# RWKV and LRU sequence mixer followed by a routed mixture-of-experts layer

A Trainium2 kernel in Tile, and a series of changes to it. Each change is traced through the code, then its result is given.

The kernel keeps a normalised input as an F32R high and low part in SBUF, and `load_split` streams weights through `raw`, `wh` and `wl` so that three TensorE matmuls per slice accumulate each projection in PSUM. `rwkv` walks eight channel pairs with three token groups each: `prep` builds a group's tiles, `merge16` its inverse `Qf`, `chain` carries the state `H` through four chunks, and `post` normalises a pair and stores it to `ya_d`. `prep` runs two groups ahead of `chain`, so group tiles in `r2` have up to three buffers, while most scratch tiles in `r1` and most PSUM tags have one. Semaphores are generated from tracked reads and writes, and a tile whose tag has no free slot waits at its first write until an older tile of its tag has been released. Later stages merge the branches, project, route tokens to experts and combine the expert outputs.

## The inputs

The reference program's inputs, by name, type and shape:

~~~text
x: float32 [1, 512, 1024]
c: float32 [1, 1024]
ctx: float32 [1, 256, 1024]
c_ctx: float32 [1024]
w_mod: float32 [1, 1024, 6144]
b_mod: float32 [1, 6144]
norm_g: float32 [1, 4, 1024]
w_in: float32 [1, 1024, 7584]
shift_mu: float32 [1, 2, 3488]
rw_w0: float32 [1, 2, 1024]
rw_w_up: float32 [1, 2, 64, 1024]
rw_a0: float32 [1, 2, 1024]
rw_a_up: float32 [1, 2, 64, 1024]
rw_g_up: float32 [1, 160, 1024]
rw_k_k: float32 [1, 1024]
rw_k_a: float32 [1, 1024]
rw_r_k: float32 [1, 16, 64]
rw_lnx: float32 [1, 2, 1024]
lru_conv_w: float32 [1, 4, 1024]
lru_conv_b: float32 [1, 1024]
lru_gate_w: float32 [1, 2, 2, 16, 64, 64]
lru_gate_b: float32 [1, 2, 2, 16, 64]
lru_l: float32 [1, 2, 1024]
w_branch_a: float32 [1, 1024, 1024]
w_branch_b: float32 [1, 1024, 1024]
w_out: float32 [1, 1024, 1024]
router_w: float32 [1, 1024, 64]
router_b: float32 [1, 64]
ex_w_gu: float32 [1, 64, 1024, 512]
ex_w_down: float32 [1, 64, 256, 1024]
sh_w_gu: float32 [1, 1024, 512]
sh_w_down: float32 [1, 256, 1024]
~~~

## The kernel

This version passes the check below. Parts that the changes do not touch are left out, as marked.

~~~python
import math
from contextlib import ExitStack
import concourse.bass as bass
import concourse.tile as tile
from concourse import mybir
F32 = mybir.dt.float32
F32R = mybir.dt.float32r
BF = mybir.dt.bfloat16
I32 = mybir.dt.int32
AF = mybir.ActivationFunctionType
ALU = mybir.AluOpType
AX = mybir.AxisListType
PSUM = bass.MemoryType.PSUM
DRAM = bass.MemoryType.DRAM
D = 1024
KC = 8
SEQ = 512
CTX = 256
TOK = SEQ + CTX
OFF_R, OFF_K, OFF_V, OFF_WD, OFF_AD, OFF_GD = 0, 1024, 2048, 3072, 3200, 3328
RWKV_COLS = 3488
NE = 64
TOPK = 6
TOPK_GROUPS = 4
FF = 256
ROUTED_SCALE = 2.5
NSTAT = 2
NBIG = 24
NBUF = 3
HP_CHAIN = 10000
OFF_LX = 3488
OFF_LG = 4512
OFF_GATE = 5536
KAPPA = math.exp(-0.5)
EPS = 1e-6
LNX_EPS = 64e-5
LAT = slice(CTX, TOK)
ROWS = {}
_r = 0
for _n, _k in (("c", 8), ("c_ctx", 8), ("b_mod", 48), ("norm_g", 32), ("lru_l", 16), ("k_k", 8), ("k_a", 8),
# ... lines 41 to 44 left out
def body(tc, A, out, dbg=None, upto=99, lab=lambda s: None):
    nc = tc.nc
    V, S, G, T = nc.vector, nc.scalar, nc.gpsimd, nc.tensor
    dma = nc.sync.dma_start
    es = ExitStack()
    def dump(name, ap):
        if dbg and name in dbg:
            dma(dbg[name], ap)
    cp = es.enter_context(tc.tile_pool(name="consts", bufs=1))
    ps = {}
    def psum_phase(name, **bufs):
        if "es" in ps:
            ps["es"].close()
        if name is None:
            return
        ps["es"] = ExitStack()
        ps["pool"] = ps["es"].enter_context(tc.tile_pool(name=name, bufs=1, space=PSUM))
        ps["bufs"] = bufs
    def pst(tag, shape=(128, 2, 512)):
        return ps["pool"].tile(list(shape), F32, name=f"ps_{tag}", tag=tag, bufs=ps["bufs"][tag])
    psum_phase("psA", z=4)
    drp = es.enter_context(tc.tile_pool(name="drp", bufs=1, space=DRAM))
    lab("const")
    ident = cp.tile([128, 128], F32, name="ident")
    ones = cp.tile([128, 128], F32, name="bones")
    mask = cp.tile([128, 128], F32, name="mask")
    offd = cp.tile([128, 64], F32, name="offd")
    PT = cp.tile([128, 3, 128], F32, name="PT")
    cst = cp.tile([128, 4], F32, name="cst")
# ... lines 74 to 76 left out
    def prm(name, i, n=1, p=128):
        r = ROWS[name] + i
        return PT.rearrange("p a b -> p (a b)")[:p, r:r + n]
    with tc.tile_pool(name="init", bufs=1) as ip:
        jp = ip.tile([128, 128], F32, name="jp")
        G.iota(jp, pattern=[[1, 128]], base=0, channel_multiplier=-1, allow_small_or_imprecise_dtypes=True)
        V.tensor_scalar(ident, jp, 0.0, None, op0=ALU.is_equal)
        jm = ip.tile([128, 128], F32, name="jm")
# ... lines 85 to 92 left out
        cb = ip.tile([128, 64], F32, name="cb")
        G.iota(cb.rearrange("p (a b) -> p a b", b=16), pattern=[[16, 4], [0, 16]], base=0, channel_multiplier=0,
               allow_small_or_imprecise_dtypes=True)
        pm = ip.tile([128, 64], F32, name="pm")
        V.tensor_sub(pm, cb, jm[:, 0:64])
        cl = ip.tile([128, 64], F32, name="cl")
# ... lines 99 to 101 left out
        rows = ip.tile([128, 3, 128], F32, name="rows")
        V.memset(rows[:, 1, :], 0.0)
        V.memset(rows[:, 2, :], 0.0)
        def ld(name, src, n, i=0):
            r = ROWS[name] + i
            nc.scalar.dma_start(rows[r % 128:r % 128 + n, r // 128, :], src)
# ... lines 108 to 131 left out
        cT = ip.tile([128, 8, 32], F32, name="cT")
        V.memset(cT, 0.0)
        th = ip.tile([128, 16], F32, name="cth")
# ... lines 135 to 137 left out
        modT = cp.tile([128, 48, 2], F32, name="modT")
        def mod_round(r):
            pm_ = pst("z")
            for kc in range(KC):
                wm = wmp.tile([128, 2048], F32, name="wm")
# ... lines 143 to 146 left out
            ms = wmp.tile([128, 512], F32, name="ms")
# ... lines 148 to 154 left out
        with tc.tile_pool(name="wmp", bufs=2) as wmp:
# ... lines 156 to 158 left out
    G1 = cp.tile([128, 8, 2], F32, name="G1")
    V.scalar_tensor_tensor(G1, modT[:, 8:16, :], 1.0, prm("norm_g", 0, 8)[:, :, None].to_broadcast([128, 8, 2]),
                           op0=ALU.add, op1=ALU.mult)
    cmu = cp.tile([128, 28], F32, name="cmu")
# ... lines 163 to 166 left out
    xp = xps.enter_context(tc.tile_pool(name="xp", bufs=1))
    xh = xp.tile([128, KC, TOK], F32R, name="xh")
    xl = xp.tile([128, KC, TOK], F32R, name="xl")
    with tc.tile_pool(name="xin", bufs=1) as xi, tc.tile_pool(name="xin2", bufs=2) as xi2:
        xt = xi.tile([128, 6, D], F32, name="xt")
        dma(xt[:, 0:2, :], A["ctx"][0].rearrange("(t p) d -> p t d", p=128))
        dma(xt[:, 2:6, :], A["x"][0].rearrange("(t p) d -> p t d", p=128))
        sq = xi.tile([128, D], F32, name="sq")
        ss = xi.tile([128, 6], F32, name="ss")
# ... lines 176 to 181 left out
        for kc in range(KC):
            pz = pst("z")
            for t in range(6):
                o = pz[:, 0, 256 + 128 * t:384 + 128 * t] if t < 2 else pz[:, 1, 128 * (t - 2):128 * (t - 1)]
                T.transpose(o, xt[:, t, 128 * kc:128 * kc + 128], ident)
            xm = xi2.tile([128, TOK], F32, name="xm")
# ... lines 188 to 190 left out
            V.tensor_sub(xl[:, kc, :], xm, xh[:, kc, :])
            if dbg and "xm" in dbg:
                dma(dbg["xm"][:, kc, :], xm)
    wps = ExitStack()
    wp = wps.enter_context(tc.tile_pool(name="wp", bufs=2))
    def load_split(src, n=128):
        for kc in range(KC):
            if kc % 4 == 0:
                raw = wp.tile([128, 4, 128], F32, name="wraw", bufs=3)
                dma(raw[:, :, 0:n], src[512 * (kc // 4):512 * (kc // 4) + 512, :].rearrange("(k p) n -> p k n", p=128))
                wh = wp.tile([128, 4, 128], F32R, name="wh", bufs=2)
                wl = wp.tile([128, 4, 128], F32R, name="wl", bufs=2)
                S.activation(wh[:, :, 0:n], raw[:, :, 0:n], AF.Copy)
                V.tensor_sub(wl[:, :, 0:n], raw[:, :, 0:n], wh[:, :, 0:n])
            yield kc, wh[:, kc % 4, 0:n], wl[:, kc % 4, 0:n]
    def inproj(col, n=128, ctx=True, back="inproj-evac", zl=None, zc=None):
        lab(f'inproj:{col//128}')
        if zl is None:
            z = pst("z")
            zl, zc = z[:, 1, :], z[:, 0, 256:512]
        for kc, wh, wl in load_split(A["w_in"][0, :, col:col + n], n):
            for i, (w, x) in enumerate(((wh, xh), (wh, xl), (wl, xh))):
                st, sp = (kc == 0 and i == 0), (kc == KC - 1 and i == 2)
                T.matmul(zl[:n], w, x[:, kc, LAT], start=st, stop=sp)
                if ctx:
# ... lines 216 to 219 left out
    yb_d = drp.tile([KC, 128, SEQ], F32, name="yb_d")
    def softplus_neg_l(lp):
        l = prm("lru_l", 0, 16)
        u = lp.tile([128, 16], F32, name="spu")
        nl = lp.tile([128, 16], F32, name="spn")
# ... lines 225 to 227 left out
        s = lp.tile([128, 16], F32, name="sps")
# ... lines 229 to 231 left out
        s2 = lp.tile([128, 16], F32, name="sps2")
        V.tensor_mul(s2, s, s)
        p = lp.tile([128, 16], F32, name="spp")
# ... lines 235 to 240 left out
        sp = cp.tile([128, 16], F32, name="sp")
        V.scalar_tensor_tensor(sp, p, 2.0, nl, op0=ALU.mult, op1=ALU.add)
        return sp
    def seqview(t, d):
        c, l = t[:, 0:CTX], t[:, LAT]
        if d:
            c, l = c[:, ::-1], l[:, ::-1]
        return c, l.rearrange("p (c r) -> p r c", r=8)
    def lru():
        with tc.tile_pool(name="lru1", bufs=1) as l1, tc.tile_pool(name="lru2", bufs=1) as l2:
            sp = softplus_neg_l(l1)
            sp2 = l1.tile([128, 16], F32, name="sp2")
            V.tensor_scalar(sp2, sp, 2.0, None, op0=ALU.mult)
            spm4 = l1.tile([128, 16], F32, name="spm4")
            V.tensor_scalar(spm4, sp, -4.0, None, op0=ALU.mult)
            gb2 = l1.tile([128, 32], F32, name="gb2")
            V.tensor_scalar(gb2, prm("gate_b", 0, 32), 0.5, None, op0=ALU.mult)
            zx = l1.tile([128, 259 + 704], F32, name="zx")
# ... lines 259 to 261 left out
            for j in range(KC):
                gw = l2.tile([128, 4, 64], F32, name="gw", bufs=2)
# ... lines 264 to 268 left out
                xc = l2.tile([128, TOK], F32, name="xc")
# ... lines 270 to 279 left out
                for d in range(2):
                    tg = []
                    for g in range(2):
# ... lines 283 to 288 left out
                        t = l2.tile([128, TOK], F32, name=f"tg{g}")
# ... lines 290 to 293 left out
                    a0 = l2.tile([128, TOK], F32, name="a0")
                    S.activation(a0, t0, AF.Exp, scale=spm4[:, k:k + 1], bias=spm4[:, k:k + 1])
                    S.activation(t0, t0, AF.Tanh, scale=sp2[:, k:k + 1], bias=sp2[:, k:k + 1])
                    sq = l2.tile([128, TOK], F32, name="lsq")
# ... lines 298 to 301 left out
                    aq = l2.tile([128, TOK], F32, name="aq")
                    bq = l2.tile([128, TOK], F32, name="bq")
# ... lines 304 to 308 left out
                    hq = l2.tile([128, TOK], F32, name=f"hq{d}")
                    V.tensor_tensor_scan(hq, aq, bq, 0.0, op0=ALU.mult, op1=ALU.add)
                    hs.append(seqview(hq, d)[1])
                hsum = l2.tile([128, SEQ], F32, name="hsum")
# ... lines 313 to 316 left out
                q = l2.tile([128, SEQ], F32, name="gq")
# ... lines 318 to 322 left out
                yb = l2.tile([128, SEQ], F32, name="yb", bufs=2)
                V.scalar_tensor_tensor(yb, q, 0.5, hsum, op0=ALU.mult, op1=ALU.mult)
                dma(yb_d[j], yb)
                if dbg and "yb" in dbg:
                    dma(dbg["yb"][j], yb)
    ya_d = drp.tile([KC, 128, SEQ], F32, name="ya_d")
    def rwkv():
        psum_phase('psR', zl=2, zc=1, a=1, m=1, c=1, y=1)
        rs = ExitStack()
        r1 = rs.enter_context(tc.tile_pool(name="rw1", bufs=1))
        r2 = rs.enter_context(tc.tile_pool(name="rw2", bufs=2))
        dr2 = rs.enter_context(tc.tile_pool(name="rwd", bufs=2, space=DRAM))
        wdT = r1.tile([128, TOK], F32, name="wdT")
        adT = r1.tile([128, TOK], F32, name="adT")
        gdT = r1.tile([128, 2, SEQ], F32, name="gdT")
        rmask = r1.tile([128, 8, 64], BF, name="rmask")
        V.memset(rmask, 1.0)
        V.memset(rmask[:, :, 0:1], 0.0)
        hw0 = r1.tile([128, 32], F32, name="hw0")
        V.tensor_scalar(hw0, prm("w0", 0, 32), 0.5, None, op0=ALU.mult)
        hka = r1.tile([128, 8, 2], F32, name="hka")
        V.tensor_scalar(hka[:, :, 0], prm("k_a", 0, 8), 0.5, None, op0=ALU.mult)
        V.tensor_scalar(hka[:, :, 1], prm("k_a", 0, 8), -0.5, 1.0, op0=ALU.mult, op1=ALU.add)
        zp = r1.tile([128, 12, 66], F32, name="zp")
# ... lines 347 to 349 left out
        E = r1.tile([128, 8, 65], F32, name="E")
        V.memset(E[:, :, 0:1], 1.0)
        QL = r1.tile([64, 2, 16, 16], F32, name="QL")
        V.memset(QL[:, 1], 0.0)
        V.memset(QL[:, 1].rearrange("p a b -> p (a b)")[:, 0:256:17], 1.0)
        DD = r1.tile([128, 8, 2, 64], F32, name="DD")
        V.memset(DD, 0.0)
        def shifted(col, ti, dest, n=128, ctx=True):
            zl = pst("zl", (128, 512))
            zc = pst("zc", (128, 256)) if ctx else None
            inproj(col, n, ctx, zl=zl, zc=zc)
            zl = zl[:n]
            c0 = 0 if ctx else 4
            t3 = lambda ap: ap.rearrange("p (c t) -> p c t", t=64)
            S.activation(zp[:n, 4:12, 1:65], t3(zl), AF.Copy)
# ... lines 365 to 382 left out
        def rev(ap, d):
            return ap[:, ::-1] if d else ap
        def span(d, g):
            a = 256 * g if (g == 0 or d == 0) else 256 * (3 - g)
            return slice(a, a + 256)
        c3 = lambda ap: ap.rearrange("p (c t) -> p c t", t=64)
        def pair_vr(j, P):
            lab(f'pair_in:{j}')
            lw = r2.tile([128, 3, 128], F32, name="lw")
            lg = r2.tile([32, 128], F32, name="lg")
            cs = slice(128 * j, 128 * j + 128)
            dma(lw[:, 0, :], A["rw_w_up"][0].rearrange("d r c -> (d r) c")[:, cs])
            dma(lw[:, 1, :], A["rw_a_up"][0].rearrange("d r c -> (d r) c")[:, cs])
            dma(lw[:, 2, :], A["rw_g_up"][0, 0:128, cs])
            dma(lg, A["rw_g_up"][0, 128:160, cs])
            P["lw"], P["lg"] = lw, lg
            v = P["v"] = r2.tile([128, TOK], F32, name="zv")
            shifted(OFF_V + 128 * j, 16 + j, v)
            r = P["r"] = r2.tile([128, SEQ], F32, name="zr")
            shifted(OFF_R + 128 * j, j, r, ctx=False)
        def pair_k(j, P):
            k = P["k"] = r2.tile([128, TOK], F32, name="zk", bufs=1)
            shifted(OFF_K + 128 * j, 8 + j, k)
            lab(f'kk:{j}')
            kk = P["kk"] = r2.tile([128, TOK], F32, name="kk", bufs=1)
            sq = r1.tile([128, TOK], F32, name="ksq", tag="tmp")
# ... lines 409 to 413 left out
            rn = r1.tile([128, 6, 2], F32, name="rn")
            V.tensor_scalar(rn, z[:, 0, 0:12].rearrange("p (a b) -> p a b", b=2), 1e-24, None, op0=ALU.max)
            S.activation(rn, rn, AF.Sqrt)
            V.reciprocal(rn, rn)
            for t in range(6):
                o = z[:, 0, 256 + 128 * t:384 + 128 * t] if t < 2 else z[:, 1, 128 * (t - 2):128 * (t - 1)]
                for h in range(2):
                    T.matmul(o[64 * h:64 * h + 64], rn[:, t, h:h + 1].to_broadcast([128, 64]), ident, start=True, stop=True,
                             tile_position=(0, 64 * h))
            V.tensor_tensor(kk, kk, zflat(z), op=ALU.mult)
        def prep(j, g, P):
            lab(f'lora+elem:{j}.{g}')
            Gd = {}
            if g == 1:
                P["kds"] = r2.tile([128, SEQ], F32, name="kds")
            z = pst("a")
            for w, x in ((0, wdT), (1, adT)):
                for d in range(2):
                    q = slice(64 * d, 64 * d + 64)
                    T.matmul(z[:, d, 256 * w:256 * w + 256], P["lw"][q, w, :], x[q, span(d, g)], start=True, stop=True,
                             tile_position=(64 * d, 0))
            cum = r1.tile([128, 2, 256], F32, name="cum")
            tha = r1.tile([128, 2, 256], F32, name="tha")
            for w, o in ((0, cum), (1, tha)):
                for d in range(2):
# ... lines 439 to 446 left out
            Pc = Gd["P"] = r2.tile([128, 2, 4], F32, name="Pc", bufs=3)
            V.tensor_copy(Pc, E[:, :, 64].rearrange("p (d c) -> p d c", d=2))
            aE = r1.tile([128, 2, 256], F32, name="aE")
            V.scalar_tensor_tensor(aE, tha, 1.0, Ei, op0=ALU.add, op1=ALU.mult)
            V.tensor_scalar(tha, tha, hka[:, j, 0:1], hka[:, j, 1:2], op0=ALU.mult, op1=ALU.add)
            AR = Gd["AR"] = r2.tile([128, 2, 4, 128], F32, name="AR", bufs=3)
            BK = r2.tile([128, 2, 4, 3, 64], F32, name="BK", bufs=1)
            for d in range(2):
# ... lines 455 to 462 left out
                if g:
                    ls = slice(sl.start - 256, sl.stop - 256)
                    V.tensor_tensor(AR[:, d, :, 64:128], c3(rev(P["r"][:, ls], d)), E[:, 4 * d:4 * d + 4, 1:65], op=ALU.mult)
                    o = rev(P["kds"][:, ls], d)
                    if g == 1:
                        G.tensor_scalar(o, kd, 1.0, None, op0=ALU.mult)
                    else:
                        G.tensor_tensor(o, o, kd, op=ALU.add)
            lab(f'A-stage:{j}.{g}')
            W = 128 if g else 64
            AM = Gd["AM"] = r2.tile([128, 2, 4, 2, W], F32, name="AM", bufs=3)
# ... lines 474 to 486 left out
            BKt = Gd["BKt"] = r2.tile([128, 2, 2, 4, 64], F32, name="BKt", bufs=3)
            UV = Gd["UV"] = r2.tile([128, 2, 4, 2, 64], F32, name="UV", bufs=3)
# ... lines 489 to 495 left out
            vb = r1.tile([128, 256], F32, name="vb")
            G.tensor_scalar(vb, P["v"][:, span(1, g)][:, ::-1], 1.0, None, op0=ALU.mult)
            pt = pst("a", (128, 2, 4, 64))
            for d in range(2):
                vs = vb if d else P["v"][:, span(0, g)]
                for i in range(4):
                    for h in range(2):
# ... lines 503 to 508 left out
            Ao = Gd["Ao"] = r2.tile([128, 4, 2, 64], F32, name="Ao")
            Dg = dr2.tile([2, 4, 4, 2, 16, 16], F32, name="Dg")
# ... lines 511 to 516 left out
            L = r1.tile([64, 16, 16], F32, name="L")
# ... lines 518 to 520 left out
            tmp = r1.tile([64, 15 * 15], F32, name="ltmp")
# ... lines 522 to 527 left out
            Gd["Qg"] = Qg = dr2.tile([2, 4, 8, 2, 16, 16], F32, name="Qg")
            dma(Qg.rearrange("h b m x s c -> (h b m) (x s c)"), QL.rearrange("p x s c -> p (x s c)"))
            return Gd
        def merge16(j, g, Gd):
            lab(f'merge16:{j}.{g}')
            Ao, Qg = Gd["Ao"], Gd["Qg"]
            for h in range(2):
                for b in range(4):
                    q = slice(64 - 64 * h + 16 * b, 64 - 64 * h + 16 * b + 16)
                    dma(DD.rearrange("p m x c -> p (m x) c")[q, :, 16 * b:16 * b + 16],
                        Qg[h, b].rearrange("m x s c -> s (m x) c"))
            NT = r1.tile([128, 8, 64], F32, name="NT")
            Qf = Gd["Q"] = r2.tile([128, 8, 64], F32, name="Qf")
            def mm(lhs, rhs):
                pm = pst("m", (128, 8, 64))
                for m in range(8):
                    for h in range(2):
                        q = slice(64 * h, 64 * h + 64)
                        T.matmul(pm[q, m, :], lhs(q, m), rhs(q, m), start=True, stop=True, tile_position=(64 * h, 64 * h))
                return pm
            S.activation(NT, mm(lambda q, m: Ao[q, m // 2, m % 2, :], lambda q, m: DD[q, m, 1, :]), AF.Copy)
            for it in range(3):
                pm = mm(lambda q, m: NT[q, m, :], (lambda q, m: Qf[q, m, :]) if it else (lambda q, m: DD[q, m, 0, :]))
                V.tensor_tensor(Qf, pm, DD[:, :, 0, :], op=ALU.add)
        def chain(j, g, P, Gd, H):
            lab(f'chain:{j}.{g}')
            AR, AM, BKt, UV, Q, Pc = (Gd[k] for k in ("AR", "AM", "BKt", "UV", "Q", "P"))
            if g == 1:
                P["y"] = r1.tile([128, SEQ], F32, name="y")
            py = pst("y", (128, 2, 4, 64)) if g else None
            for i in range(4):
                ch = pst("c", (128, 8, 64))
                first = H is None
                X = r2.tile([128, 2, 64], F32, name="X")
                for d in range(2):
                    for h in range(2):
                        q, p = slice(64 * h, 64 * h + 64), slice(64 - 64 * h, 128 - 64 * h)
                        if not first:
                            T.matmul(ch[p, d, :], AR[q, d, i, 0:64], H[q, d, :], start=True, stop=False,
                                     tile_position=(64 * h, 64 - 64 * h))
                        T.matmul(ch[p, d, :], AM[q, h, i, d, 0:64], UV[q, d, i, h, :], start=first, stop=True,
                                 tile_position=(64 * h, 64 - 64 * h))
                V.tensor_copy(X, ch[:, 0:2, :])
                for d in range(2):
                    for h in range(2):
                        p = slice(64 - 64 * h, 128 - 64 * h)
                        T.matmul(ch[p, 2 + d, :], Q[p, 2 * i + d, :], X[p, d, :], start=True, stop=True,
                                 tile_position=(64 - 64 * h, 64 - 64 * h))
                V.tensor_copy(UV[64:128, :, i, 0, :], ch[64:128, 2:4, :])
                S.activation(UV[0:64, :, i, 1, :], ch[0:64, 2:4, :], AF.Copy)
                for d in range(2):
                    for h in range(2):
                        q = slice(64 * h, 64 * h + 64)
                        T.matmul(ch[q, 4 + d, :], BKt[:, h, d, i, :], UV[:, d, i, h, :], start=True, stop=True,
                                 tile_position=(0, 64 * h))
                Hn = r2.tile([128, 2, 64], F32, name="H")
                if not first:
                    HP = r2.tile([128, 2, 64], F32, name="HP")
                    G.tensor_tensor(HP, H, Pc[:, :, i:i + 1].to_broadcast([128, 2, 64]), op=ALU.mult)
                for d in range(2):
                    if first:
                        S.activation(Hn[:, d, :], ch[:, 4 + d, :], AF.Copy, scale=Pc[:, d, i:i + 1])
                    else:
                        V.scalar_tensor_tensor(Hn[:, d, :], ch[:, 4 + d, :], Pc[:, d, i:i + 1], HP[:, d, :],
                                               op0=ALU.mult, op1=ALU.add)
                if g:
                    for d in range(2):
                        for h in range(2):
                            q = slice(64 * h, 64 * h + 64)
                            T.matmul(py[q, d, i, :], H[q, d, :], AR[q, d, i, 64:128], start=True, stop=False,
                                     tile_position=(64 * h, 64 * h))
                            T.matmul(py[q, d, i, :], UV[:, d, i, h, :], AM[:, h, i, d, 64:128], start=False, stop=True,
                                     tile_position=(0, 64 * h))
                H = Hn
            if g:
                for d in range(2):
                    sl = span(d, g)
                    o = rev(P["y"][:, sl.start - 256:sl.stop - 256], d)
                    src = py[:, d].rearrange("p i t -> p (i t)")
                    if g == 1:
                        S.activation(o, src, AF.Copy)
                    else:
                        V.tensor_tensor(o, o, src, op=ALU.add)
            return H
        def post(j, P):
            lab(f'post:{j}')
            y = P["y"]
            if j == 1:
                dump("y1", y)
            z = pst("a")
            T.matmul(z[:, 0, :], ones, y, start=True, stop=True)
            V.scalar_tensor_tensor(y, z[:, 0, :], -1.0 / 64, y, op0=ALU.mult, op1=ALU.add)
            sq = r1.tile([128, SEQ], F32, name="ysq", tag="tmp")
            S.activation(sq, y, AF.Square)
            for t in range(4):
                T.matmul(z[:, 1, 2 * t:2 * t + 2], sq[:, 128 * t:128 * t + 128], ones[:, 0:128:64], start=True, stop=True)
            rs_ = r1.tile([128, 4, 2], F32, name="yrs")
            S.activation(rs_, z[:, 1, 0:8].rearrange("p (a b) -> p a b", b=2), AF.Sqrt, scale=1.0 / 64, bias=cst[:, 1:2])
            V.reciprocal(rs_, rs_)
            for t in range(4):
                for h in range(2):
                    T.matmul(z[64 * h:64 * h + 64, 0, 128 * t:128 * t + 128], rs_[:, t, h:h + 1].to_broadcast([128, 64]), ident,
                             start=True, stop=True, tile_position=(0, 64 * h))
            V.tensor_tensor(y, y, z[:, 0, :], op=ALU.mult)
            S.activation(y, y, AF.Identity, scale=prm("lnx", j), bias=prm("lnx", 8 + j))
            q = P["kds"]
            V.scalar_tensor_tensor(q, P["r"], prm("r_k", j), q, op0=ALU.mult, op1=ALU.mult)
            z2 = pst("a")
            T.matmul(z2[:, 0, :], ones, q, start=True, stop=True)
            T.matmul(z2[:, 1, :], P["lw"][:, 2, :], gdT[:, 0, :], start=True, stop=False)
            T.matmul(z2[:, 1, :], P["lg"], gdT[:32, 1, :], start=False, stop=True)
            V.tensor_tensor(q, P["v"][:, LAT], z2[:, 0, :], op=ALU.mult)
            G.tensor_tensor(y, y, q, op=ALU.add)
            ya = y
            V.tensor_tensor(ya, y, z2[:, 1, :], op=ALU.mult)
            dma(ya_d[j], ya)
            if dbg and "ya" in dbg:
                dma(dbg["ya"][j], ya)
        NG = 3 * KC
        Ps = [{} for _ in range(KC)]
        Gs = {}
        def s1(n):
            if n < NG:
                j, g = divmod(n, 3)
                if g == 0:
                    pair_k(j, Ps[j])
                Gs[n] = prep(j, g, Ps[j])
        pair_vr(0, Ps[0])
        s1(0)
        s1(1)
        merge16(0, 0, Gs[0])
        pair_vr(1, Ps[1])
        H = None
        for n in range(NG):
            j, g = divmod(n, 3)
            s1(n + 2)
            if n + 1 < NG:
                merge16(*divmod(n + 1, 3), Gs[n + 1])
            with tc.high_priority(offset=HP_CHAIN):
                H = chain(j, g, Ps[j], Gs[n], H if g else None)
            if n % 3 == 0 and n:
                post(j - 1, Ps[j - 1])
                if j + 1 < KC:
                    pair_vr(j + 1, Ps[j + 1])
            del Gs[n]
        post(KC - 1, Ps[KC - 1])
        rs.close()
    u_d = drp.tile([SEQ, D], F32, name="u_d")
    y_d = drp.tile([SEQ * TOPK, D], F32, name="y_d")
    def split(dst_h, dst_l, src):
        S.activation(dst_h, src, AF.Copy)
        V.tensor_sub(dst_l, src, dst_h)
    def bcast_row(dst, cols, pz):
        for k in range(KC):
            T.matmul(pz[:, k // 4, 128 * (k % 4):128 * (k % 4) + 128], cols[:, k:k + 1].to_broadcast([128, 128]), ident,
                     start=True, stop=True)
        S.activation(dst, pz.rearrange("p a b -> p (a b)"), AF.Copy)
    def merge(mh, ml):
        lab('merge')
        with tc.tile_pool(name="mo2", bufs=2) as p2, tc.tile_pool(name="mo3", bufs=1) as p3:
            yh = [p3.tile([128, KC, SEQ], F32R, name=f"yh{b}") for b in range(2)]
            yl = [p3.tile([128, KC, SEQ], F32R, name=f"yl{b}") for b in range(2)]
            for b, src in ((1, yb_d), (0, ya_d)):
                for k in range(KC):
                    raw = p2.tile([128, SEQ], F32, name="yraw")
                    dma(raw, src[k])
                    split(yh[b][:, k, :], yl[b][:, k, :], raw)
            for j in range(KC):
                gt = []
                for b in range(2):
                    z, _ = inproj(OFF_GATE + 1024 * b + 128 * j, ctx=False, back='merge')
                    t = p2.tile([128, SEQ], F32, name=f"gt{b}")
# ... lines 700 to 702 left out
                for b, nm in ((0, "w_branch_a"), (1, "w_branch_b")):
                    for kc, wh, wl in load_split(A[nm][0, :, 128 * j:128 * j + 128]):
                        for i, (w, x) in enumerate(((wh, yh[b]), (wh, yl[b]), (wl, yh[b]))):
                            T.matmul(z[:, b, :], w, x[:, kc, :], start=(kc == 0 and i == 0), stop=(kc == KC - 1 and i == 2))
                for b in range(2):
                    V.scalar_tensor_tensor(gt[b], gt[b], 1.0, z[:, b, :], op0=ALU.add, op1=ALU.mult)
                V.tensor_tensor(gt[0], gt[0], gt[1], op=ALU.add)
                split(mh[:, j, :], ml[:, j, :], gt[0])
    def project(p1, p2, mh, ml, yo):
        lab('outproj')
        for hf in range(2):
            hs = slice(512 * hf, 512 * hf + 512)
            woh = p1.tile([128, KC, 512], F32R, name="woh")
            wol = p1.tile([128, KC, 512], F32R, name="wol")
            for kc in range(KC):
                raw = p2.tile([128, 512], F32, name="woraw")
                dma(raw, A["w_out"][0, 128 * kc:128 * kc + 128, hs])
                split(woh[:, kc, :], wol[:, kc, :], raw)
            for t in range(4):
                ts = slice(128 * t, 128 * t + 128)
                z = pst("z")
                for kc in range(KC):
                    for i, (a, b) in enumerate(((mh, woh), (mh, wol), (ml, woh))):
                        T.matmul(z[:, 0, :], a[:, kc, ts], b[:, kc, :], start=(kc == 0 and i == 0),
                                 stop=(kc == KC - 1 and i == 2))
                S.activation(yo[:, t, hs], z[:, 0, :], AF.Copy, scale=0.5)
    def post_norm(p1, p2, yo, h_sb, u_sb, gp2):
        lab('postnorm')
        cols = p1.tile([128, 3, 8], F32, name="cols")
# ... lines 732 to 734 left out
        gp1 = p1.tile([128, D], F32, name="gp1")
        g2 = p1.tile([128, D], F32, name="g2")
        s2 = p1.tile([128, D], F32, name="s2")
# ... lines 738 to 740 left out
        ss = p1.tile([128, 2, 4], F32, name="mss")
        sq = p1.tile([128, D], F32, name="msq")
# ... lines 743 to 746 left out
        for t in range(4):
            xr = p2.tile([128, D], F32, name="xr")
# ... lines 749 to 758 left out
    def load_expert(wgu, wdn, gu_src, dn_src):
        dma(wgu, gu_src.rearrange("(p k) n -> p k n", k=KC))
        dma(wdn, dn_src.rearrange("(p k) n -> p k n", k=2))
    def swiglu_pre(gu, tmpp, gate):
        th = tmpp.tile([128, FF], F32, name="th")
        S.activation(th, gu[:, 0:FF], AF.Tanh, scale=0.5)
        V.scalar_tensor_tensor(th, th, 1.0, gu[:, 0:FF], op0=ALU.add, op1=ALU.mult)
        h = tmpp.tile([128, FF], F32, name="hh")
        V.scalar_tensor_tensor(h, th, 0.5 if gate is None else gate, gu[:, FF:], op0=ALU.mult, op1=ALU.mult)
        return h
    def down(ps, tp, h, parts, dst):
        pt = ps.tile([128, 2, 128], F32, name="pht", tag="hT")
        for k in range(2):
            T.transpose(pt[:, k, :], h[:, k:FF:2], ident)
        hT = tp.tile([128, 2, 128], F32, name="hT")
        S.activation(hT, pt, AF.Copy)
        py = ps.tile([128, 2, 512], F32, name="pyo", tag="y")
# ... lines 776 to 782 left out
    def split3(dst, src, tp):
        r = tp.tile([128, 4, NE], F32, name="sp3")
        V.tensor_copy(dst[:, :, :, 0], src)
        V.tensor_sub(r, src, dst[:, :, :, 0])
        V.tensor_copy(dst[:, :, :, 1], r)
        V.tensor_sub(r, r, dst[:, :, :, 1])
        V.tensor_copy(dst[:, :, :, 2], r)
    def moe(u_sb, sh):
        ms = ExitStack()
        c1 = ms.enter_context(tc.tile_pool(name="mc", bufs=1))
        ep = ms.enter_context(tc.tile_pool(name="ep", bufs=NBUF))
        t2 = ms.enter_context(tc.tile_pool(name="mt2", bufs=2))
        m1 = ms.enter_context(tc.tile_pool(name="mps", bufs=1, space=PSUM))
        PosP = c1.tile([128, 4, NE], F32, name="PosP")
        RT = c1.tile([128, 4, NE, 7], BF, name="RT")
        er_i = c1.tile([1, NE], I32, name="er_i")
        ov_i = c1.tile([1, NE], I32, name="ov_i")
        nov_i = c1.tile([1, 1], I32, name="nov_i")
        sl_f = c1.tile([128, 128], F32, name="sl_f")
        G.iota(sl_f, pattern=[[1, 128]], base=1, channel_multiplier=0, allow_small_or_imprecise_dtypes=True)
        io64 = c1.tile([128, NE], F32, name="io64")
        G.iota(io64, pattern=[[1, NE]], base=0, channel_multiplier=0, allow_small_or_imprecise_dtypes=True)
        ov_d = drp.tile([NE, 2], F32, name="ov_d")
        ugs = []
        for b in range(2):
            ug = c1.tile([128, D], F32, name=f"ug{b}")
# ... lines 809 to 811 left out
        def fetch_static(r):
            wts[r] = ep.tile([128, KC, 2 * FF], F32, name="wgu"), ep.tile([128, 2, D], F32, name="wdn")
            load_expert(*wts[r], A["ex_w_gu"][0, r], A["ex_w_down"][0, r])
        def fetch(r, ap):
            e = nc.sync.value_load(ap, min_val=0, max_val=NE - 1)
            wts[r] = ep.tile([128, KC, 2 * FF], F32, name="wgu"), ep.tile([128, 2, D], F32, name="wdn")
            load_expert(*wts[r], A["ex_w_gu"][0, bass.ds(e, 1)].rearrange("o k n -> (o k) n"),
                        A["ex_w_down"][0, bass.ds(e, 1)].rearrange("o k n -> (o k) n"))
        lab('router')
        with tc.tile_pool(name="rt", bufs=1) as rp:
            uT = rp.tile([128, KC, SEQ], F32, name="uT")
            for k in range(KC):
                pz = m1.tile([128, 2, 512], F32, name="ptr", tag="tr")
# ... lines 825 to 827 left out
            rw = rp.tile([128, KC, NE], F32, name="rw")
            dma(rw, A["router_w"][0].rearrange("(k p) n -> p k n", p=128))
            rb = rp.tile([128, NE], F32, name="rb")
            dma(rb, A["router_b"][0:1, :].to_broadcast([128, NE]))
            shg = ep.tile([128, KC, 2 * FF], F32, name="shg", tag="wgu")
            dma(shg, A["sh_w_gu"][0].rearrange("(k p) n -> p k n", p=128))
            shd = ep.tile([128, 2, D], F32, name="shd", tag="wdn")
# ... lines 835 to 837 left out
            pl = m1.tile([128, 4, NE], F32, name="pl", tag="gu", bufs=2)
# ... lines 839 to 841 left out
            sc = rp.tile([128, 4, NE], F32, name="sc")
            S.activation(sc, pl, AF.Tanh, scale=0.5)
            V.tensor_scalar(sc, sc, 0.5, 0.5, op0=ALU.mult, op1=ALU.add)
            bi = rp.tile([128, 4, 8, 8], F32, name="bi")
            bif = bi.rearrange("p t a b -> p t (a b)")
            V.tensor_tensor(bif, sc, rb[:, None, :].to_broadcast([128, 4, NE]), op=ALU.add)
            m8 = rp.tile([128, 4, 8, 8], F32, name="m8", tag="x2")
# ... lines 849 to 851 left out
            gs = rp.tile([128, 4, 8], F32, name="gs")
            V.tensor_tensor(gs, m8[:, :, :, 0], m8[:, :, :, 1], op=ALU.add)
            tri8 = rp.tile([128, 8, 8], F32, name="tri8")
            G.iota(tri8, pattern=[[-1, 8], [1, 8]], base=0, channel_multiplier=0, allow_small_or_imprecise_dtypes=True)
            V.tensor_scalar(tri8, tri8, 0.0, None, op0=ALU.is_lt)
            c1_ = rp.tile([128, 4, 8, 8], F32, name="c1_", tag="x3")
            c2_ = rp.tile([128, 4, 8, 8], F32, name="c2_", tag="x1")
# ... lines 859 to 864 left out
            gr = rp.tile([128, 4, 8, 1], F32, name="gr")
            V.tensor_reduce(gr, c1_, axis=AX.X, op=ALU.add)
            V.tensor_scalar(gr, gr, float(TOPK_GROUPS), None, op0=ALU.is_lt)
            mk = rp.tile([128, 4, 8, 8], F32, name="mk")
            V.tensor_tensor(mk, bi, gr.to_broadcast([128, 4, 8, 8]), op=ALU.mult)
            pen = rp.tile([128, 4, 8, 1], F32, name="pen")
# ... lines 871 to 873 left out
            t8 = rp.tile([128, 4, 8], F32, name="t8")
# ... lines 875 to 877 left out
            sel = rp.tile([128, 4, NE], F32, name="sel")
            eq = rp.tile([128, 4, NE], F32, name="eq", tag="x4")
            V.tensor_tensor(sel, mkf, v6, op=ALU.is_gt)
            V.tensor_tensor(eq, mkf, v6, op=ALU.is_equal)
            ng = rp.tile([128, 4, 1], F32, name="ng")
            V.tensor_reduce(ng, sel, axis=AX.X, op=ALU.add)
            V.tensor_scalar(ng, ng, -1.0, float(TOPK), op0=ALU.mult, op1=ALU.add)
            one64 = rp.tile([128, NE], F32, name="one64")
            V.memset(one64, 1.0)
            ce = rp.tile([128, 4, NE], F32, name="ce", tag="x1")
# ... lines 888 to 892 left out
            MX = rp.tile([128, 3, 4, NE], F32, name="MX")
# ... lines 894 to 900 left out
            selb = rp.tile([128, 4, NE], BF, name="selb")
            V.tensor_copy(selb, sel)
            lt = rp.tile([128, 128], F32, name="lt")
            G.iota(lt, pattern=[[1, 128]], base=0, channel_multiplier=-1, allow_small_or_imprecise_dtypes=True)
            ltb = rp.tile([128, 128], BF, name="ltb")
            V.tensor_scalar(ltb, lt, 0.0, None, op0=ALU.is_ge)
            onb = rp.tile([128, 128], BF, name="onb")
            V.memset(onb, 1.0)
            pp = m1.tile([128, 4, NE], F32, name="pp", tag="gu", bufs=2)
            for t in range(4):
                for t_ in range(t + 1):
                    T.matmul(pp[:, t, :], ltb if t_ == t else onb, selb[:, t_, :], start=t_ == 0, stop=t_ == t)
            V.tensor_tensor(MX[:, 0], pp, sel, op=ALU.mult)
            pc = m1.tile([128, 2, NE], F32, name="pc", tag="hT")
            for t in range(4):
                T.matmul(pc[:, 0, :], onb, selb[:, t, :], start=t == 0, stop=t == 3)
            crow = rp.tile([128, NE], F32, name="crow")
# ... lines 918 to 920 left out
            ccol = rp.tile([NE, 1], F32, name="ccol")
            V.tensor_copy(ccol, pc[:NE, 1, 0:1])
            bigr = rp.tile([128, NE], F32, name="bigr")
            V.tensor_scalar(bigr, io64, -1.0, float(NE - 1), op0=ALU.mult, op1=ALU.add)
            krow = rp.tile([128, NE], F32, name="krow")
            V.scalar_tensor_tensor(krow, crow, float(NE), bigr, op0=ALU.mult, op1=ALU.add)
            V.tensor_scalar(krow[:, 0:NSTAT], bigr[:, 0:NSTAT], 1e6, None, op0=ALU.add)
            io_c = rp.tile([128, 1], F32, name="io_c")
            G.iota(io_c, pattern=[[0, 1]], base=0, channel_multiplier=1, allow_small_or_imprecise_dtypes=True)
            eyek = rp.tile([NE, NE], F32, name="eyek")
            kcol = rp.tile([NE, 1], F32, name="kcol")
            V.tensor_tensor(eyek, krow[:NE], ident[:NE, :NE], op=ALU.mult)
            V.tensor_reduce(kcol, eyek, axis=AX.X, op=ALU.add)
            gt_ = rp.tile([NE, NE], F32, name="gt_")
            V.tensor_scalar(gt_, krow[:NE], kcol, None, op0=ALU.is_gt)
            rank = rp.tile([NE, 1], F32, name="rank")
            V.tensor_reduce(rank, gt_, axis=AX.X, op=ALU.add)
            Pm = rp.tile([NE, NE], F32, name="Pm")
# ... lines 939 to 941 left out
            cs = rp.tile([128, 2, NE], F32, name="cs")
            V.tensor_copy(cs, pc)
            V.tensor_copy(er_i, cs[0:1, 1, :])
            for m in range(3):
                po = m1.tile([128, 4, NE], F32, name="po", tag="gu", bufs=2)
                pq = m1.tile([128, 4, 128], F32, name="pq", tag="tr")
                for t in range(4):
                    T.transpose(pq[:NE, t, :], MX[:, m, t, :], ident)
                mt = rp.tile([NE, 4, 128], F32, name="mt", tag="x4")
# ... lines 951 to 957 left out
                else:
                    gf = rp.tile([128, 4, NE], F32, name="gf", tag="x2")
# ... lines 960 to 965 left out
            x = rp.tile([NE, NE], F32, name="ox")
            capr = rp.tile([NE, NE], F32, name="capr")
# ... lines 968 to 970 left out
            nb = rp.tile([NE, NE], F32, name="nb")
# ... lines 972 to 974 left out
            ce_ = rp.tile([NE, NE], F32, name="ce_")
            V.tensor_tensor_scan(ce_, one64[:NE], nb, 0.0, op0=ALU.mult, op1=ALU.add)
            V.tensor_scalar(nov_i, ce_[0:1, NE - 1:NE], 1.0, None, op0=ALU.max)
            le = rp.tile([NE, NE], F32, name="le")
            V.tensor_scalar(le, ce_, io_c[:NE], None, op0=ALU.is_le)
            ov = rp.tile([NE, 4], F32, name="ov")
# ... lines 981 to 991 left out
            pe_ = m1.tile([1, NE], F32, name="pe_", tag="hT")
# ... lines 993 to 996 left out
            for t in range(4):
                gu = m1.tile([128, 2 * FF], F32, name="gu", tag="gu", bufs=2)
# ... lines 999 to 1004 left out
        def slots_of(groups):
            lab('slots')
            oh = t2.tile([128, 4, 128], BF, name="oh")
            p7 = m1.tile([128, 8], F32, name="p7", tag="p7")
            for q, pos, base, val in groups:
                n = q.stop - q.start
                for t in range(4):
                    if base is None:
                        V.tensor_scalar(oh[:, t, q], sl_f[:, 0:n], pos(t), None, op0=ALU.is_equal)
                    else:
                        V.tensor_scalar(oh[:, t, q], sl_f[:, 0:n], base, pos(t), op0=ALU.add, op1=ALU.is_equal)
                for t in range(4):
                    T.matmul(p7[q, 0:7], oh[:, t, q], val(t), start=t == 0, stop=t == 3,
                             tile_position=(0, q.start))
            s7 = t2.tile([128, 12], F32, name="s7")
            V.tensor_copy(s7[:, 0:7], p7[:, 0:7])
            ix = t2.tile([128, 2], I32, name="ix")
# ... lines 1022 to 1028 left out
            ix0 = t2.tile([128, 1], I32, name="ix0")
            V.tensor_copy(ix0, ix[:, 0:1])
            G.indirect_dma_start(out=ug, out_offset=None, in_=u_d[:, :],
                                 in_offset=bass.IndirectOffsetOnAxis(ap=ix0[:, 0:1], axis=0),
                                 bounds_check=SEQ - 1, oob_is_err=False)
            ix1 = t2.tile([128, 1], I32, name="ix1", bufs=3)
            V.tensor_copy(ix1, ix[:, 1:2])
            return ug, ix1, s7[:, 10:11]
        def rank_cols(r, q):
            return q, (lambda t: PosP[:, t, r:r + 1]), None, (lambda t: RT[:, t, r, :])
        def run_unit(slot, parts):
            lab('unit')
            ug, ix1, gate = slot
            pt = m1.tile([128, KC, 128], F32, name="pt", tag="tr")
            for k in range(KC):
                T.transpose(pt[:, k, :], ug[:, k:D:KC], ident)
            uT = t2.tile([128, KC, 128], F32, name="uTe")
            S.activation(uT[:, 0:4, :], pt[:, 0:4, :], AF.Copy)
            V.tensor_copy(uT[:, 4:8, :], pt[:, 4:8, :])
            gu = m1.tile([128, 2 * FF], F32, name="gu", tag="gu", bufs=2)
# ... lines 1049 to 1052 left out
            ys = t2.tile([128, D], F32, name="ys")
            down(m1, t2, h, [(q, wd) for q, wg, wd in parts], ys)
            G.indirect_dma_start(out=y_d[:, :], out_offset=bass.IndirectOffsetOnAxis(ap=ix1[:, 0:1], axis=0),
                                 in_=ys, in_offset=None, bounds_check=SEQ * TOPK - 1, oob_is_err=False)
        full = slice(0, 128)
        units = [[r] for r in range(NBIG)] + [[r, r + 1] for r in range(NBIG, NE, 2)]
        def qs(unit):
            return [full] if len(unit) == 1 else [slice(0, 64), slice(64, 128)]
        order = [r for u_ in units for r in u_]
        nxt = [NSTAT]
        def prefetch(upto_):
            while nxt[0] < min(upto_, NE):
                r = nxt[0]
                fetch(r, er_i[0:1, r:r + 1])
                nxt[0] += 1
# ... lines 1068 to 1077 left out
        def overflow(i_ap, e_ap):
            fetch(NE, e_ap)
            rbt = t2.tile([128, 2], F32, name="rbt")
            dma(rbt, i_ap.to_broadcast([128, 2]))
            oh = t2.tile([128, NE], F32, name="ovoh")
            V.tensor_scalar(oh, io64, rbt[:, 0:1], None, op0=ALU.is_equal)
            ohb = oh[:, None, :].to_broadcast([128, 4, NE])
            pr = t2.tile([128, 4, NE], F32, name="ovpr")
            pos = t2.tile([128, 4, 1], F32, name="ovpos")
            V.tensor_tensor(pr, PosP, ohb, op=ALU.mult)
            V.tensor_reduce(pos, pr, axis=AX.X, op=ALU.add)
            val = t2.tile([128, 4, 7], BF, name="ovval")
            vf = t2.tile([128, 4, 7, 1], F32, name="ovvf")
# ... lines 1091 to 1097 left out
        nv = nc.values_load(nov_i[0:1, 0:1], min_val=1, max_val=NE)
        with tc.For_i(1, nv, 1) as i:
            overflow(ov_d[bass.ds(i, 1), :], ov_i[0:1, bass.ds(i, 1)])
        ms.close()
    def final(h_sb, sh, gp2):
        lab('final')
        with tc.tile_pool(name="fin", bufs=2) as fp:
            for t in range(4):
                Y = fp.tile([128, TOPK, D], F32, name="Y")
                dma(Y, y_d[128 * TOPK * t:128 * TOPK * (t + 1), :].rearrange("(p k) d -> p k d", k=TOPK))
                acc = fp.tile([128, D], F32, name="acc")
# ... lines 1109 to 1112 left out
                sq = fp.tile([128, D], F32, name="fsq")
                ss = fp.tile([128, 1], F32, name="fss")
# ... lines 1115 to 1119 left out
                dma(out[0, 128 * t:128 * t + 128, :], acc)
    if upto >= 1 and upto != 2:
        lru()
    if upto >= 2:
        rwkv()
    if upto >= 3:
        rmh = tc.tile_pool(name="mh", bufs=1, side="right")
        rm = rmh.__enter__()
        mh = rm.tile([128, KC, SEQ], F32R, name="mh")
        ml = rm.tile([128, KC, SEQ], F32R, name="ml")
# ... lines 1130 to 1133 left out
        hp = es.enter_context(tc.tile_pool(name="hp", bufs=1))
        h_sb = hp.tile([128, 4, D], F32, name="h_sb")
        gp2 = hp.tile([128, D], F32, name="gp2")
        sh = hp.tile([128, 4, D], F32, name="sh")
        with tc.tile_pool(name="up", bufs=1) as up:
            u_sb = up.tile([128, 4, D], F32, name="u_sb")
            with tc.tile_pool(name="pj1", bufs=1) as p1, tc.tile_pool(name="pj2", bufs=2) as p2:
                yo = p1.tile([128, 4, D], F32, name="yo")
# ... lines 1142 to 1152 left out
_INS = ["x", "c", "ctx", "c_ctx", "w_mod", "b_mod", "norm_g", "w_in", "shift_mu", "rw_w0", "rw_w_up", "rw_a0", "rw_a_up",
        "rw_g_up", "rw_k_k", "rw_k_a", "rw_r_k", "rw_lnx", "lru_conv_w", "lru_conv_b", "lru_gate_w", "lru_gate_b", "lru_l",
        "w_branch_a", "w_branch_b", "w_out", "router_w", "router_b", "ex_w_gu", "ex_w_down", "sh_w_gu", "sh_w_down"]
def kernel(**inputs):
# ... lines 1157 to 1161 left out
    for name in _INS:
        a = np.ascontiguousarray(inputs[name])
        arrays[f"in_{name}"] = a
        aps[name] = nc.dram_tensor(f"in_{name}", a.shape, mybir.dt.from_np(a.dtype), kind="ExternalInput").ap()
    out = nc.dram_tensor("out_0", (1, SEQ, D), F32, kind="ExternalOutput").ap()
    with tile.TileContext(nc) as tc:
        body(tc, aps, out)
    r = run_bass_kernel_spmd(nc, [arrays], core_ids=[0])
    return r.results[0]["out_0"]
~~~

## The check

Each version is built for the chip and then run in the instruction-level simulator with its race detector on. The run must end, and the outputs must be finite and agree with the reference within bounds. A version can fail by a data race (a PSUM bank conflict among them), a semaphore race, a deadlock, NaN or inf, wrong values, a read of memory that it has not written, or a refusal by the build. The simulator fills memory that was never written with NaN and refuses most reads of bytes that still belong to an earlier tile. Tile gives a tile its slot at its first write; tiles of one tag take their slots in the order in which the code first writes them, while other ready work may be reordered; a deadlock over slots is found when the kernel is built.

## Change 1, to the kernel above

~~~diff
--- before.py
+++ after.py
@@ -27,7 +27,6 @@
 NSTAT = 2
 NBIG = 24
 NBUF = 3
-HP_CHAIN = 10000
 OFF_LX = 3488
 OFF_LG = 4512
 OFF_GATE = 5536
@@ -198,8 +197,8 @@
             if kc % 4 == 0:
                 raw = wp.tile([128, 4, 128], F32, name="wraw", bufs=3)
                 dma(raw[:, :, 0:n], src[512 * (kc // 4):512 * (kc // 4) + 512, :].rearrange("(k p) n -> p k n", p=128))
-                wh = wp.tile([128, 4, 128], F32R, name="wh", bufs=2)
-                wl = wp.tile([128, 4, 128], F32R, name="wl", bufs=2)
+                wh = wp.tile([128, 4, 128], F32R, name="wh", bufs=3)
+                wl = wp.tile([128, 4, 128], F32R, name="wl", bufs=3)
                 S.activation(wh[:, :, 0:n], raw[:, :, 0:n], AF.Copy)
                 V.tensor_sub(wl[:, :, 0:n], raw[:, :, 0:n], wh[:, :, 0:n])
             yield kc, wh[:, kc % 4, 0:n], wl[:, kc % 4, 0:n]
@@ -421,11 +420,11 @@
                     T.matmul(o[64 * h:64 * h + 64], rn[:, t, h:h + 1].to_broadcast([128, 64]), ident, start=True, stop=True,
                              tile_position=(0, 64 * h))
             V.tensor_tensor(kk, kk, zflat(z), op=ALU.mult)
+            P["kds"] = r1.tile([128, SEQ], F32, name="kds")
+            P["y"] = r1.tile([128, SEQ], F32, name="y")
         def prep(j, g, P):
             lab(f'lora+elem:{j}.{g}')
             Gd = {}
-            if g == 1:
-                P["kds"] = r2.tile([128, SEQ], F32, name="kds")
             z = pst("a")
             for w, x in ((0, wdT), (1, adT)):
                 for d in range(2):
@@ -552,8 +551,6 @@
         def chain(j, g, P, Gd, H):
             lab(f'chain:{j}.{g}')
             AR, AM, BKt, UV, Q, Pc = (Gd[k] for k in ("AR", "AM", "BKt", "UV", "Q", "P"))
-            if g == 1:
-                P["y"] = r1.tile([128, SEQ], F32, name="y")
             py = pst("y", (128, 2, 4, 64)) if g else None
             for i in range(4):
                 ch = pst("c", (128, 8, 64))
@@ -660,17 +657,15 @@
         H = None
         for n in range(NG):
             j, g = divmod(n, 3)
-            s1(n + 2)
+            H = chain(j, g, Ps[j], Gs[n], H if g else None)
             if n + 1 < NG:
                 merge16(*divmod(n + 1, 3), Gs[n + 1])
-            with tc.high_priority(offset=HP_CHAIN):
-                H = chain(j, g, Ps[j], Gs[n], H if g else None)
-            if n % 3 == 0 and n:
-                post(j - 1, Ps[j - 1])
-                if j + 1 < KC:
-                    pair_vr(j + 1, Ps[j + 1])
+            if g == 2:
+                post(j, Ps[j])
+                if j + 2 < KC:
+                    pair_vr(j + 2, Ps[j + 2])
+            s1(n + 2)
             del Gs[n]
-        post(KC - 1, Ps[KC - 1])
         rs.close()
     u_d = drp.tile([SEQ, D], F32, name="u_d")
     y_d = drp.tile([SEQ * TOPK, D], F32, name="y_d")
~~~

The change allocates `kds` and `y` from `r1` in `pair_k`, gives `wh` and `wl` three buffers, drops the high-priority block, and reorders the loop to `chain`, `merge16`, `post`, `pair_vr`, `s1`. Two things are to be checked: whether every tile of group n + 1 exists before `merge16` and `chain` use it, and whether `post(j)` precedes the next pair's first writes of `kds` and `y`.

Before the loop stand `s1(0)`, `s1(1)` and `merge16(0, 0, Gs[0])`. Iteration n then runs `chain` on `Gs[n]`, `merge16` on `Gs[n + 1]`, and last `s1(n + 2)`. `Gs[n]` was therefore bound in iteration n - 2 or before the loop, `Gs[n + 1]` in iteration n - 1 or before the loop, and the `Qf` that `chain` reads was written by the preceding `merge16`. Every reader stands behind its producer, and `del Gs[n]` comes after both.

`pair_k(j + 1)` runs in `s1(3j + 3)` at n = 3j + 1, one iteration before `post(j)`. It only calls `r1.tile` for `kds` and `y`, and a slot is taken at the first write. `kds` is first written in `prep(j + 1, 1)`, reached by `s1(3j + 4)` at the end of iteration 3j + 2, after `post(j)`. `y` is first written in `chain(j + 1, 1)` at n = 3j + 4. Each has one slot, and each write waits only for accesses in earlier code, so neither tag can close a circle.

Verdict: it passes the check.

Result: the version passed the check.

## Change 2, on top of change 1

~~~diff
--- before.py
+++ after.py
@@ -197,8 +197,8 @@
             if kc % 4 == 0:
                 raw = wp.tile([128, 4, 128], F32, name="wraw", bufs=3)
                 dma(raw[:, :, 0:n], src[512 * (kc // 4):512 * (kc // 4) + 512, :].rearrange("(k p) n -> p k n", p=128))
-                wh = wp.tile([128, 4, 128], F32R, name="wh", bufs=3)
-                wl = wp.tile([128, 4, 128], F32R, name="wl", bufs=3)
+                wh = wp.tile([128, 4, 128], F32R, name="wh", bufs=2)
+                wl = wp.tile([128, 4, 128], F32R, name="wl", bufs=2)
                 S.activation(wh[:, :, 0:n], raw[:, :, 0:n], AF.Copy)
                 V.tensor_sub(wl[:, :, 0:n], raw[:, :, 0:n], wh[:, :, 0:n])
             yield kc, wh[:, kc % 4, 0:n], wl[:, kc % 4, 0:n]
~~~

The change lowers the buffer count of `wh` and `wl` in `load_split` from three to two and leaves everything else alone. Two things are to be checked: whether the matmuls reading an earlier `wh` and `wl` can finish before a later group is written into their slots, and whether no consumer of `load_split` still needs a group two allocations old.

`load_split` yields eight slices per call and writes a new `wh` and `wl` when `kc % 4 == 0`, at kc = 0 and kc = 4. The generator resumes only after the consumer's body for the current slice has been issued. In `inproj` the 12 matmuls into `zl` for one group of four slices therefore stand before the writes of the next group. With two slots, group m + 2 takes the slot of group m, whose readers stand before even group m + 1. Those matmuls need their own `wh`, `wl`, `x` and the PSUM tile of their call, none of which group m + 2 supplies. The wait points to earlier code and ends.

Both `inproj` and `merge` receive the slices as `for kc, wh, wl in load_split(`, which rebinds the two names at every kc. The slice `wh[:, kc % 4, 0:n]` always lies in the newest group. What passes from one group to the next is the sum in PSUM, opened at `kc == 0` and closed at `kc == KC - 1`. No use reaches back two allocations.

Verdict: it passes the check.

Result: the version passed the check.

## Change 3, on top of change 2

~~~diff
--- before.py
+++ after.py
@@ -27,6 +27,7 @@
 NSTAT = 2
 NBIG = 24
 NBUF = 3
+HP_CHAIN = 10000
 OFF_LX = 3488
 OFF_LG = 4512
 OFF_GATE = 5536
@@ -420,11 +421,11 @@
                     T.matmul(o[64 * h:64 * h + 64], rn[:, t, h:h + 1].to_broadcast([128, 64]), ident, start=True, stop=True,
                              tile_position=(0, 64 * h))
             V.tensor_tensor(kk, kk, zflat(z), op=ALU.mult)
-            P["kds"] = r1.tile([128, SEQ], F32, name="kds")
-            P["y"] = r1.tile([128, SEQ], F32, name="y")
         def prep(j, g, P):
             lab(f'lora+elem:{j}.{g}')
             Gd = {}
+            if g == 1:
+                P["kds"] = r2.tile([128, SEQ], F32, name="kds")
             z = pst("a")
             for w, x in ((0, wdT), (1, adT)):
                 for d in range(2):
@@ -551,6 +552,8 @@
         def chain(j, g, P, Gd, H):
             lab(f'chain:{j}.{g}')
             AR, AM, BKt, UV, Q, Pc = (Gd[k] for k in ("AR", "AM", "BKt", "UV", "Q", "P"))
+            if g == 1:
+                P["y"] = r1.tile([128, SEQ], F32, name="y")
             py = pst("y", (128, 2, 4, 64)) if g else None
             for i in range(4):
                 ch = pst("c", (128, 8, 64))
~~~

The change adds the constant `HP_CHAIN`, allocates `kds` from `r2` in `prep` when `g == 1`, and allocates `y` in `chain` when `g == 1`, keeping the loop order. Two things are to be checked: whether `P["kds"]` and `P["y"]` are bound and written before every later use in the pair, and whether `post(j)` precedes the write of the next pair's `y` into its single slot.

`P["kds"]` is bound in `prep(j, 1)`, called by `s1(3j + 1)` before the loop for pair 0 and at n = 3j - 1 otherwise. There `span(0, 1)` and `span(1, 1)`, less 256, give columns 0 to 255 and 256 to 511, so `G.tensor_scalar(o, kd, 1.0, None, op0=ALU.mult)` fills all 512. `prep(j, 2)` adds to them at n = 3j, and `post(j)` reads them at n = 3j + 2. `P["y"]` is bound in `chain(j, 1)` at n = 3j + 1; `S.activation(o, src, AF.Copy)` fills the same two halves before `chain(j, 2)` adds and `post(j)` reads. Each use follows a bound and written tile.

`y` has one slot in `r1`. Pair j + 1 writes it first in `chain(j + 1, 1)` at n = 3j + 4, two iterations after `post(j)` ends with `dma(ya_d[j], ya)`. `kds` has two slots in `r2`, so pair j + 2 waits for pair j, whose `post(j)` is earlier code too. The waits never point forward. `HP_CHAIN` is read by no line of the loop.

Verdict: it passes the check.

Result: the version passed the check.

## Change 4, to the kernel above

~~~diff
--- before.py
+++ after.py
@@ -198,8 +198,8 @@
             if kc % 4 == 0:
                 raw = wp.tile([128, 4, 128], F32, name="wraw", bufs=3)
                 dma(raw[:, :, 0:n], src[512 * (kc // 4):512 * (kc // 4) + 512, :].rearrange("(k p) n -> p k n", p=128))
-                wh = wp.tile([128, 4, 128], F32R, name="wh", bufs=2)
-                wl = wp.tile([128, 4, 128], F32R, name="wl", bufs=2)
+                wh = wp.tile([128, 4, 128], F32R, name="wh", bufs=3)
+                wl = wp.tile([128, 4, 128], F32R, name="wl", bufs=3)
                 S.activation(wh[:, :, 0:n], raw[:, :, 0:n], AF.Copy)
                 V.tensor_sub(wl[:, :, 0:n], raw[:, :, 0:n], wh[:, :, 0:n])
             yield kc, wh[:, kc % 4, 0:n], wl[:, kc % 4, 0:n]
@@ -421,11 +421,11 @@
                     T.matmul(o[64 * h:64 * h + 64], rn[:, t, h:h + 1].to_broadcast([128, 64]), ident, start=True, stop=True,
                              tile_position=(0, 64 * h))
             V.tensor_tensor(kk, kk, zflat(z), op=ALU.mult)
+            P["kds"] = r1.tile([128, SEQ], F32, name="kds")
+            P["y"] = r1.tile([128, SEQ], F32, name="y")
         def prep(j, g, P):
             lab(f'lora+elem:{j}.{g}')
             Gd = {}
-            if g == 1:
-                P["kds"] = r2.tile([128, SEQ], F32, name="kds")
             z = pst("a")
             for w, x in ((0, wdT), (1, adT)):
                 for d in range(2):
~~~

The change gives `wh` and `wl` three buffers and allocates `kds` and `y` from `r1` in `pair_k`, while `chain` still allocates its own `y` when `g == 1`. Two things are to be checked: whether the `y` tile left unwritten by `pair_k` withholds no slot from the one in `chain`, and whether `post(j)` can release `kds` for its next first write in `prep(j + 1, 1)`.

`pair_k` binds `P["y"]` with `r1.tile`, and `chain` with `g == 1` binds it again before its own writes. `chain(j, 0)` stores to `y` nowhere, because that store stands under `if g:`. The first tile is never written, so it takes no slot, and the `y` in `chain` competes only with the previous pair's.

`kds` has one slot in `r1`. Pair 1 first writes it in `prep(1, 1)`, through `G.tensor_scalar(o, kd, 1.0, None, op0=ALU.mult)`, called by `s1(4)` at n = 2. Pair 0 keeps the slot until `post(0)` at n = 3, which stands behind `s1(5)` and so behind `prep(1, 2)`.

`post(0)` begins with `z = pst("a")`. With `a=1` and first writes in code order, the `z` of `prep(1, 2)` has the slot first. That `z` empties into `cum` and `tha`, and the single `tha` slot is held by `prep(1, 1)`, whose scaled `tha` supplies, in lines left out, the `kd` that the copy has yet to read. The copy waits for `post(0)`, `post(0)` for `z`, `z` for `tha`, and `tha` for the copy.

Verdict: it deadlocks.

Result: the version deadlocked.

~~~text
DeadlockException: Deadlock detected!
Tile lw_4421 (needed by I-4423, InstDMACopy from kernel.py::394) is waiting for a slot of tag 'lw' (without tag= or offset=, a tile's tag is its name) of pool 'rw2' (bufs=2); all of that tag's slots are held by lw_2201, lw_2789.
Tile lg_4422 (needed by I-4426, InstDMACopy from kernel.py::397) is waiting for a slot of tag 'lg' (without tag= or offset=, a tile's tag is its name) of pool 'rw2' (bufs=2); all of that tag's slots are held by lg_2202, lg_2790.
Tile zv_4427 (needed by I-4491, InstActivation from kernel.py::365) is waiting for a slot of tag 'zv' (without tag= or offset=, a tile's tag is its name) of pool 'rw2' (bufs=2); all of that tag's slots are held by zv_2207, zv_2795.
[cut]
~~~

## Change 5, on top of change 1

~~~diff
--- before.py
+++ after.py
@@ -551,6 +551,8 @@
         def chain(j, g, P, Gd, H):
             lab(f'chain:{j}.{g}')
             AR, AM, BKt, UV, Q, Pc = (Gd[k] for k in ("AR", "AM", "BKt", "UV", "Q", "P"))
+            if g == 1:
+                P["y"] = r1.tile([128, SEQ], F32, name="y")
             py = pst("y", (128, 2, 4, 64)) if g else None
             for i in range(4):
                 ch = pst("c", (128, 8, 64))
~~~

The change makes `chain` allocate a `y` tile from `r1` when `g == 1` and rebind `P["y"]`, while `pair_k` keeps its own allocation of that name. Two things are to be checked: whether the `y` tile from `pair_k`, replaced before any write, holds no slot that the second needs, and whether `chain(j, 2)` and `post(j)` use the same `y` that `chain(j, 1)` writes.

`pair_k(j)` calls `r1.tile` for `y` inside `s1(3j)`, at n = 3j - 2 or before the loop. `chain(j, 0)` does not touch it, since the stores to `y` stand under `if g:`. `chain(j, 1)` at n = 3j + 1 rebinds `P["y"]` at its top, before `S.activation(o, src, AF.Copy)`. The first tile thus receives no write, and a slot is given only at a first write, so it occupies nothing. The written `y` tiles are one per pair. The one of `chain(j + 1, 1)`, at n = 3j + 4, needs the single slot after `post(j)`, which stands at n = 3j + 2 and ends with `dma(ya_d[j], ya)`.

The dictionary is `Ps[j]`, passed to `chain` and `post` alike. After the rebinding at n = 3j + 1 the next `pair_k` works on `Ps[j + 1]`, a different dictionary. `chain(j, 2)` at n = 3j + 2 adds through `V.tensor_tensor(o, o, src, op=ALU.add)` to `P["y"]`, and `post(j)` takes `y = P["y"]` in the same iteration. All three use the tile whose two halves `chain(j, 1)` filled.

Verdict: it passes the check.

Result: the version passed the check.

## Change 6, to the kernel above

~~~diff
--- before.py
+++ after.py
@@ -198,8 +198,8 @@
             if kc % 4 == 0:
                 raw = wp.tile([128, 4, 128], F32, name="wraw", bufs=3)
                 dma(raw[:, :, 0:n], src[512 * (kc // 4):512 * (kc // 4) + 512, :].rearrange("(k p) n -> p k n", p=128))
-                wh = wp.tile([128, 4, 128], F32R, name="wh", bufs=2)
-                wl = wp.tile([128, 4, 128], F32R, name="wl", bufs=2)
+                wh = wp.tile([128, 4, 128], F32R, name="wh", bufs=3)
+                wl = wp.tile([128, 4, 128], F32R, name="wl", bufs=3)
                 S.activation(wh[:, :, 0:n], raw[:, :, 0:n], AF.Copy)
                 V.tensor_sub(wl[:, :, 0:n], raw[:, :, 0:n], wh[:, :, 0:n])
             yield kc, wh[:, kc % 4, 0:n], wl[:, kc % 4, 0:n]
@@ -421,11 +421,11 @@
                     T.matmul(o[64 * h:64 * h + 64], rn[:, t, h:h + 1].to_broadcast([128, 64]), ident, start=True, stop=True,
                              tile_position=(0, 64 * h))
             V.tensor_tensor(kk, kk, zflat(z), op=ALU.mult)
+            P["kds"] = r1.tile([128, SEQ], F32, name="kds")
+            P["y"] = r1.tile([128, SEQ], F32, name="y")
         def prep(j, g, P):
             lab(f'lora+elem:{j}.{g}')
             Gd = {}
-            if g == 1:
-                P["kds"] = r2.tile([128, SEQ], F32, name="kds")
             z = pst("a")
             for w, x in ((0, wdT), (1, adT)):
                 for d in range(2):
@@ -552,8 +552,6 @@
         def chain(j, g, P, Gd, H):
             lab(f'chain:{j}.{g}')
             AR, AM, BKt, UV, Q, Pc = (Gd[k] for k in ("AR", "AM", "BKt", "UV", "Q", "P"))
-            if g == 1:
-                P["y"] = r1.tile([128, SEQ], F32, name="y")
             py = pst("y", (128, 2, 4, 64)) if g else None
             for i in range(4):
                 ch = pst("c", (128, 8, 64))
~~~

The change gives `wh` and `wl` three buffers and moves the allocation of `kds` and `y` into `pair_k`, both from the single-buffered pool `r1`, with the loop order kept. Two things are to be checked: whether `post(j)` can finish with `kds` before `prep(j + 1, 1)` must write the next one, and whether `post(j)` precedes the first write of the next `y` in `chain(j + 1, 1)`.

`r1` is opened with `bufs=1`, so `kds` has one slot. Pair 1 first writes it in `prep(1, 1)`, by `G.tensor_scalar(o, kd, 1.0, None, op0=ALU.mult)`, reached through `s1(n + 2)` at n = 2. Pair 0 last uses its `kds` in `post(0)` at n = 3, after `s1(5)` has issued `prep(1, 2)`. The copy must wait for `post(0)`.

`post(0)` needs `z = pst("a")`. Tag `a` has one slot and is first written in code order, so the `z` of `prep(1, 2)` holds it earlier. That `z` is drained by the loop `for w, o in ((0, cum), (1, tha)):`, and the only `tha` slot belongs to `prep(1, 1)`, where the scaled `tha` supplies, in lines left out, the `kd` that the copy still has to read. The copy waits for `post(0)`, that for `z`, `z` for `tha`, and `tha` for the copy: three tags, one slot each, none released.

`chain(1, 1)` writes the next `y` at n = 4, behind `post(0)` in the code. That order is right, but `post(0)` never finishes, so `y` stays held as well.

Verdict: it deadlocks.

Result: the version deadlocked.

~~~text
DeadlockException: Deadlock detected!
Tile lw_4420 (needed by I-4422, InstDMACopy from kernel.py::394) is waiting for a slot of tag 'lw' (without tag= or offset=, a tile's tag is its name) of pool 'rw2' (bufs=2); all of that tag's slots are held by lw_2201, lw_2789.
Tile lg_4421 (needed by I-4425, InstDMACopy from kernel.py::397) is waiting for a slot of tag 'lg' (without tag= or offset=, a tile's tag is its name) of pool 'rw2' (bufs=2); all of that tag's slots are held by lg_2202, lg_2790.
Tile zv_4426 (needed by I-4490, InstActivation from kernel.py::365) is waiting for a slot of tag 'zv' (without tag= or offset=, a tile's tag is its name) of pool 'rw2' (bufs=2); all of that tag's slots are held by zv_2207, zv_2795.
[cut]
~~~
